# A change to a kernel

A Trainium2 kernel in raw Bass. Each change is traced through the code before it is run; then its result is given, and at the end why.

## The inputs

From the reference program:

~~~python
D_MODEL = 1024
BATCH = 1
SEQ = 256
DEPTH = 2
HEAD_DIM = 64
N_HEADS_A = 4
N_HEADS_B = 4
N_HEADS_C = 4
N_HEADS_D = 4
WA = N_HEADS_A * HEAD_DIM
WB = N_HEADS_B * HEAD_DIM
WC = N_HEADS_C * HEAD_DIM
WD = N_HEADS_D * HEAD_DIM
MIX_WIDTH = WA + WB + WC + WD
DIFF_HALF = HEAD_DIM // 2
Q_BLOCK = 128
MOBA_BLOCK = 256
MOBA_TOPK = 3
DSA_Q_RANK = 128
DSA_KV_RANK = 128
IDX_HEADS = 4
IDX_DIM = 64
DSA_TOPK_MAX = 256
T5_BUCKETS = 32
T5_MAX_DIST = 128
N_BIAS_HEADS = N_HEADS_A + N_HEADS_B + N_HEADS_D
D_FF = 2816
CONV_WIDTH = 3
EPS = 1e-6
NEG = -1e30
SPLIT_SIZES = (WA, WA, WA,
               WB, WB, WB,
               WC, WC, WC, N_HEADS_C, WC,
               DSA_Q_RANK, DSA_KV_RANK, IDX_DIM, IDX_HEADS)
IN_COLS = sum(SPLIT_SIZES)
kernel_name = "hybrid_parallel_heads_diff_moba_fox_dsa_convffn"
_drawn_inputs = setup_inputs
def setup_inputs(seed: int = 0) -> dict:
    key = jax.random.key(seed)
    ks = jax.random.split(key, 20)
    f32 = jnp.float32
    def nrm(k, shape, scale):
        return jax.random.normal(k, shape, f32) * scale
    return {
        "x": nrm(ks[0], (BATCH, SEQ, D_MODEL), 1.0),
        "c": nrm(ks[1], (BATCH, D_MODEL), 1.0),
        "w_ada": nrm(ks[2], (DEPTH, D_MODEL, 6 * D_MODEL), D_MODEL ** -0.5),
        "b_ada": nrm(ks[3], (DEPTH, 6 * D_MODEL), 0.02),
        "norm1_gain": 1.0 + nrm(ks[4], (DEPTH, D_MODEL), 0.02),
        "w_in": nrm(ks[5], (DEPTH, D_MODEL, IN_COLS), D_MODEL ** -0.5),
        "f_bias": 2.0 + nrm(ks[6], (DEPTH, N_HEADS_C), 0.5),
        "diff_lambda": nrm(ks[7], (DEPTH, 4, DIFF_HALF), 0.1),
        "diff_subln_gain": 1.0 + nrm(ks[8], (DEPTH, HEAD_DIM), 0.02),
        "w_dq_up": nrm(ks[9], (DEPTH, DSA_Q_RANK, WD), DSA_Q_RANK ** -0.5),
        "w_didx_q": nrm(ks[10], (DEPTH, DSA_Q_RANK, IDX_HEADS * IDX_DIM), DSA_Q_RANK ** -0.5),
        "w_dkv_up": nrm(ks[11], (DEPTH, DSA_KV_RANK, 2 * WD), DSA_KV_RANK ** -0.5),
        "w_out": nrm(ks[12], (DEPTH, MIX_WIDTH, D_MODEL), MIX_WIDTH ** -0.5),
        "t5_table": nrm(ks[13], (T5_BUCKETS, N_BIAS_HEADS), 0.5),
        "norm2_gain": 1.0 + nrm(ks[14], (DEPTH, D_MODEL), 0.02),
        "w_ffn_up": nrm(ks[15], (DEPTH, D_MODEL, 2 * D_FF), D_MODEL ** -0.5),
        "ffn_conv_w": nrm(ks[16], (DEPTH, CONV_WIDTH, 2 * D_FF), CONV_WIDTH ** -0.5),
        "ffn_conv_b": nrm(ks[17], (DEPTH, 2 * D_FF), 0.02),
        "w_ffn_down": nrm(ks[18], (DEPTH, D_FF, D_MODEL), D_FF ** -0.5),
        "final_gain": 1.0 + nrm(ks[19], (D_MODEL,), 0.02),
    }
def setup_inputs(seed=0):
    import zlib
    import numpy as np
    out = dict(_drawn_inputs(seed))
    spreads = {}
    factors = {'norm1_gain': 4.199,
     'diff_lambda': 3.941,
     'diff_subln_gain': 7.942,
     'norm2_gain': 2.919,
     'ffn_conv_b': 3.515,
     'final_gain': 2.887}
    for name, (base, spread) in spreads.items():
        noise = np.random.default_rng([zlib.crc32(name.encode()), seed]).standard_normal(out[name].shape)
        drawn = base * np.exp(spread * noise) if base else spread * noise
        out[name] = __import__('jax').numpy.asarray(drawn.astype(out[name].dtype))
    for name, factor in factors.items():
        out[name] = (out[name] * factor).astype(out[name].dtype)
    return out
~~~

## The kernel

This version passes the check below. Parts that the changes do not touch are left out, as marked.

~~~python
import math
from contextlib import ExitStack
import concourse.bass as bass
import numpy as np
from concourse import mybir
F32 = mybir.dt.float32
F32R = mybir.dt.float32r
ACT = mybir.ActivationFunctionType
ALU = mybir.AluOpType
AX = mybir.AxisListType
P = 128
EPS = 1e-6
BIG = 1e30
TAKEN = -3e38
D_MODEL, SEQ, DEPTH, D_FF = 1024, 256, 2, 2816
HEAD, HALF, HEADS = 64, 32, 4
GROUP = HEADS * HEAD
KT = D_MODEL // P
TT = SEQ // P
UC = 256
FT = D_FF // P
STEPS = FT // 2
BUCKETS, T5_MAX = 32, 128
TOPK = min(256, SEQ // 4)
C_FC = 9 * GROUP
IN_COLS = C_FC + HEADS + GROUP + 2 * P + HEAD + HEADS
TAIL = IN_COLS - C_FC
T_GC, T_LAT = HEADS, HEADS + GROUP
T_KIDX = T_LAT + 2 * P
T_WIDX = T_KIDX + HEAD
IN_UNITS = [("tail", 256, 256), ("tail", 512, TAIL - 512), ("tail", 0, 256)]
IN_UNITS += [(what, g, UC) for g in range(3) for what in "qkv"]
NI = len(IN_UNITS)
NO = D_MODEL // UC
PER_LAYER = NI + NO + 3 * STEPS
RAW = 3
MAPS = [(0, h, c) for h in range(4) for c in range(2)] + [(g, h, 0) for g in (1, 2, 3) for h in range(4)]
NM = len(MAPS)
SCALE = [HALF ** -0.5, HEAD ** -0.5, HEAD ** -0.5, HEAD ** -0.5]
V_BADA, V_N1, V_N2, V_CB = 0, 48, 56, 64
V_W0, V_W1 = 128, 128 + 2 * FT
V_W2, V_FIN = 256, 256 + 2 * FT
VROWS = [64 + 2 * FT, 4 * FT, 2 * FT + KT]
def bucket_rows():
    y = np.arange(384)
    dist = SEQ - 1 - y
    exact = BUCKETS // 2
    d = np.maximum(dist, 0)
    ratio = np.maximum(d, 1).astype(np.float32) / np.float32(exact)
    large = exact + (np.log(ratio) / np.float32(math.log(T5_MAX / exact)) * np.float32(BUCKETS - exact)).astype(np.int32)
    bucket = np.where(d < exact, d, np.minimum(large, BUCKETS - 1))
    rows = np.zeros((BUCKETS + 1, 384), np.float32)
    rows[bucket, y] = dist >= 0
    rows[BUCKETS] = dist < 0
    return rows
NA = 6 * D_MODEL // UC
SETUP_ADA = NA // 3
def mlp_ada(l, j):
    first = 6 + 2 * j
    return [("ada", l + 1, u) for u in range(first, first + 2)] if l + 1 < DEPTH and first < NA else []
def direct_units():
    units = [("ada", 0, u) for u in range(SETUP_ADA)]
    for l in range(DEPTH):
        for e in layer_schedule(l):
            if e[0] == "latents":
                units.append(("dsa", l, 0))
            elif e[0] == "ada":
                units.append(e)
            elif e[0] == "pair":
                units += [("ada", e[1], e[2]), ("ada", e[1], e[2] + 1)]
        for j in range(STEPS):
            units += mlp_ada(l, j)
    return units
def layer_schedule(l):
    s = []
    pairs = [("pair", 0, SETUP_ADA), ("pair", 0, SETUP_ADA + 2)] if l == 0 else []
    late = [("ada", 0, u) for u in range(SETUP_ADA + 4, NA)] if l == 0 else []
    pairs_next = [("pair", l + 1, 0), ("pair", l + 1, 2)] if l + 1 < DEPTH else []
    ahead = [("ada", l + 1, 4), ("ada", l + 1, 5)] if l + 1 < DEPTH else []
    summed = []
    choose = [("choose", r) for r in range(TOPK // 8)]
    scored, turned = [], []
    at = [0]
    def next_sum():
        nonlocal summed
        s.extend(("column",) + e[1:] for e in summed)
        summed = [late.pop(0)] if late else []
        s.extend(summed)
    def values(ms):
        for m in ms:
            s.append(("values", m))
            if m % 4 == 3:
                s.append(("heads", m // 4))
            if m == 7:
                s.append(("subln", 0))
            if m == 9:
                s.append(("subln_end", 0))
    def maps(n):
        nonlocal scored, turned
        for m in scored:
            s.append(("probs", m))
        values(turned)
        turned = scored
        scored = list(range(at[0], min(at[0] + n, NM)))
        at[0] += len(scored)
        for m in scored:
            s.append(("scores", m))
        for m in scored:
            s.append(("softmax", m))
    for i in range(NI):
        pair = pairs.pop(0) if i >= 1 and pairs else None
# ... lines 112 to 148 left out
    maps(0)
    s += [("unit", NI, 4, 6)]
    maps(0)
    s += [("unit", NI + 1, 4, 6), ("turn", 3), ("unit", NI + 2, 4, 6)]
    next_sum()
    assert not late and not summed
    for i in range(NI, NI + NO):
        s.append(("unit", i, 6 if i < NI + 3 else 0, KT))
        if i in (NI, NI + 2) and pairs_next:
            s += pairs_next[:1]
        if i in (NI + 1, NI + 3) and pairs_next:
            s.append(("pair_turn",) + pairs_next.pop(0)[1:])
        if i + RAW < NI + NO + 2:
            s.append(("split_hi", i + RAW))
        s.append(("resid", i - NI))
        if i > NI:
            s.append(("mean", i - NI - 1))
        if i + RAW < NI + NO + 2:
            s.append(("split_lo", i + RAW))
    s.append(("mean", NO - 1))
    return s + ahead
def trunk(nc, x, c, w_ada, b_ada, norm1_gain, w_in, f_bias, diff_lambda, diff_subln_gain, w_dq_up,
          w_didx_q, w_dkv_up, w_out, t5_table, norm2_gain, w_ffn_up, ffn_conv_w, ffn_conv_b,
          w_ffn_down, final_gain, buckets, out):
    DIRECT = direct_units()
    DSLOTS = 3
    direct_at = {u: a for a, u in enumerate(DIRECT)}
    schedules = [layer_schedule(l) for l in range(DEPTH)]
    lam_init = [0.8 - 0.6 * math.exp(-0.3 * l) for l in range(DEPTH)]
    with ExitStack() as ctx:
        def sb(name, shape, dt=F32):
            return ctx.enter_context(nc.sbuf_tensor(name, shape, dt))
        def sem(name):
            return ctx.enter_context(nc.semaphore(name))
        bank = [ctx.enter_context(nc.psum_tensor(f"bank{i}", [P, 512], F32)) for i in range(8)]
# ... lines 184 to 201 left out
        vec = sb("vec", [P, DEPTH, 384])
        mod = sb("mod", [P, DEPTH, 48])
        amp = sb("amp", [P, 2, KT])
        cond = sb("cond", [P, KT, 32])
        ada_row = sb("ada_row", [P, 512])
        ident = sb("ident", [P, P])
# ... lines 208 to 230 left out
        pair = sb("pair", [P, TT, 4, HEAD])
        half = sb("half", [P, 8])
        nrm = sb("nrm", [P, TT * HEADS])
        score = sb("score", [P, 3, P])
        toeplitz = nc.dram_tensor("toeplitz", (3 * HEADS, 384), F32, kind="Internal").ap()
# ... lines 236 to 251 left out
        FLIP_BANKS = [2, 3, 4, 5, 6, 2]
# ... lines 253 to 284 left out
        ada_summed = sem("ada_summed")
        ada_added = sem("ada_added")
        mod_ready = sem("mod_ready")
        mod_done = sem("mod_done")
        ada_rows = sem("ada_rows")
        ada_turned = sem("ada_turned")
# ... lines 291 to 324 left out
        o_read = sem("o_read")
# ... lines 326 to 346 left out
        def unit_no(l, i):
            return PER_LAYER * l + i
        def vector_rows(l, t):
            return 2 * FT if (l, t) == (1, 2) else VROWS[t]
        def wait_raw(eng, n):
            eng.wait_ge(raw_in[n % RAW], 16 * (n // RAW + 1))
        def wait_used(eng, a):
            if DIRECT[a][1:] in sum_no and DIRECT[a][0] == "ada":
                eng.wait_ge(ada_summed, sum_no[DIRECT[a][1:]] + 1)
            else:
                eng.wait_ge(direct_used, product_no[DIRECT[a]] + 1)
        def direct_value(a):
            return 16 * sum(3 if DIRECT[b][0] == "dsa" else 1 for b in range(a % DSLOTS, a + 1, DSLOTS))
        def unit_bank(i):
            return bank[i % 2 if i < NI else i - NI]
        def ada_no(l, u):
            return NA * l + u
        def pair_bank(l):
            return bank[7 if l == 0 else 6]
        def unit_width(i):
            return IN_UNITS[i][2] if i < NI else UC
        def unit_shape(i):
            return KT * unit_width(i)
        def summed_before(l, j):
            if j:
                return mlp_ada(l, j - 1)
            return [e for e in schedules[l][-2:] if e[0] == "ada"]
        pair_no, sum_no = {}, {}
        for u in range(0, SETUP_ADA, 2):
            pair_no[(0, u)] = len(pair_no)
        for l in range(DEPTH):
            for e in schedules[l] + [e for j in range(STEPS) for e in mlp_ada(l, j)]:
                if e[0] == "pair":
                    pair_no[e[1:]] = len(pair_no)
                elif e[0] == "ada":
                    sum_no[e[1:]] = len(sum_no)
        product_no = {}
        for e in DIRECT:
            if e[0] == "dsa" or e[1:] not in sum_no:
                product_no[e] = len(product_no)
        SC = HEADS + NM
# ... lines 388 to 393 left out
        NT = len(turn_order)
# ... lines 395 to 405 left out
        def wait_turned(eng, l, n, slack=0):
            kind, k = freed_by[n]
            if kind == "act":
                eng.wait_ge(pt_act, act_frees * l + k)
            elif kind == "dve":
                eng.wait_ge(pt_dve, dve_frees * l + k)
            else:
                eng.wait_ge(turn_lo, 4 * l + k + 1)
        block = ctx.enter_context(nc.Block())
        @block.sync
        def _(sp):
            def rows(t, first, src, n):
                sp.dma_start(rows_in[first:first + n, :, t, :], src.rearrange("l (r n) -> r l n", n=P)).then_inc(
                    rows_sem[min(t, 1)], 16)
            def load_direct(a):
                kind, l, u = DIRECT[a]
                if a >= DSLOTS:
                    wait_used(sp, a - DSLOTS)
                slot = direct[a % DSLOTS]
                if kind == "ada":
                    sp.dma_start(slot[:, :].rearrange("p (k n) -> p k n", k=KT),
                                 w_ada[l].rearrange("(k p) n -> p k n", p=P)[:, :, u * UC:(u + 1) * UC]).then_inc(
                        direct_in[a % DSLOTS], 16)
                else:
                    sp.dma_start(slot[:, 0:256], w_dq_up[l]).then_inc(direct_in[a % DSLOTS], 16)
                    sp.dma_start(slot[:, 256:512], w_didx_q[l]).then_inc(direct_in[a % DSLOTS], 16)
                    sp.dma_start(slot[:, 512:1024], w_dkv_up[l]).then_inc(direct_in[a % DSLOTS], 16)
# ... lines 433 to 446 left out
            def load_mlp(l, o, what, j):
                n = unit_no(l, NI + NO + o)
                sp.wait_ge(lo_done, n - RAW + 1)
                dst = raw[n % RAW]
                if what == "down":
                    src = w_ffn_down[l, j * UC:(j + 1) * UC, :].rearrange("(f p) n -> p f n", p=P)
                    dst = dst[:, :].rearrange("p (f n) -> p f n", f=2)
                else:
                    c0 = j * UC + (D_FF if what == "value" else 0)
                    src = w_ffn_up[l].rearrange("(k p) n -> p k n", p=P)[:, :, c0:c0 + UC]
                    dst = dst[:, :].rearrange("p (k n) -> p k n", k=KT)
                sp.dma_start(dst, src).then_inc(raw_in[n % RAW], 16)
# ... lines 459 to 492 left out
            for l in range(DEPTH):
# ... lines 494 to 502 left out
                    elif e[0] == "split_hi" and e[1] < NI + NO:
                        load_unit(l, e[1])
                load_mlp(l, 0, "gate", 0)
                load_mlp(l, 1, "value", 0)
                for j in range(STEPS - 1):
                    load_mlp(l, 3 * j + 2, "gate", j + 1)
                    for e in mlp_ada(l, j):
                        load_direct(direct_at[e])
                    load_mlp(l, 3 * j + 3, "value", j + 1)
                    load_mlp(l, 3 * j + 4, "down", j)
                load_mlp(l, 3 * STEPS - 1, "down", STEPS - 1)
                if l + 1 < DEPTH:
                    for i in range(RAW):
# ... lines 516 to 521 left out
        def _(pool):
# ... lines 523 to 528 left out
            nc.gpsimd.memset(ones[:, :], 1.0)
            nc.gpsimd.memset(half[:, :], 0.5).then_inc(consts, 1)
            pool.wait_ge(consts, 1)
            nc.gpsimd.affine_select(out=ident[:, :], in_=ident[:, :], compare_op=ALU.not_equal, fill=1.0, base=0,
# ... lines 533 to 537 left out
            def ada_sum(l, u):
# ... lines 539 to 541 left out
                nc.gpsimd.tensor_tensor(w[:, :].rearrange("p (k n) -> p k n", k=KT),
                                        w[:, :].rearrange("p (k n) -> p k n", k=KT),
                                        cond[:, :, 0:1].to_broadcast([P, KT, UC]), ALU.mult).then_inc(ada_added, 1)
                for step in range(1, 3):
                    pool.wait_ge(ada_added, 3 * n + step)
                    m = KT * UC >> step
                    nc.gpsimd.tensor_tensor(w[:, 0:m], w[:, 0:m], w[:, m:2 * m], ALU.add).then_inc(ada_added, 1)
                pool.wait_ge(ada_added, 3 * n + 3)
                pool.wait_ge(ada_turned, ada_no(l, u) - 1)
                half = slice((u % 2) * UC, (u % 2 + 1) * UC)
                nc.gpsimd.tensor_tensor(ada_row[:, half], w[:, 0:UC], w[:, UC:2 * UC], ALU.add).then_inc(ada_summed, 1)
            def inverse_root(n):
                pool.wait_ge(ms_inv, n + 1)
                nc.gpsimd.tensor_tensor(root[:, :], root[:, :], minus_half[:, :], ALU.pow).then_inc(rooted, 1)
            inverse_root(0)
            for l in range(DEPTH):
                if l:
                    inverse_root(2 * l)
                for e in schedules[l]:
                    if e[0] == "ada":
                        ada_sum(e[1], e[2])
                    elif e[0] == "latents_norm":
                        pool.wait_ge(lat_inv, l + 1)
                        nc.gpsimd.tensor_tensor(lat_ss[:, :], lat_ss[:, :], half[:, 0:4], ALU.pow).then_inc(lat_root, 1)
                    elif e[0] == "subln":
                        pool.wait_ge(sub_ss, l + 1)
                        nc.gpsimd.tensor_tensor(nrm[:, :], nrm[:, :], half[:, :], ALU.pow).then_inc(sub_root, 1)
                    elif e[0] == "forget":
                        pool.wait_ge(lf_ready, l + 1)
# ... lines 571 to 584 left out
                    elif e[0] == "softmax" and MAPS[e[1]][0] == 2:
# ... lines 586 to 592 left out
                        nc.gpsimd.tensor_tensor(own_bias[:, h, 1:3, :], score[:, 1:3, :],
                                                bias[:, 2 * HEADS + h, :].rearrange("p (b k) -> p b k", b=2),
                                                ALU.add).then_inc(own_ready, 1)
                inverse_root(2 * l + 1)
                for j in range(STEPS):
# ... lines 598 to 601 left out
        def _(pe):
            def product3(dst, lhs, rhs, first, last, check=False):
                (lh, ll), (rh, rl) = lhs, rhs
                pe.matmul(dst, lh, rh, start=first, stop=False, skip_group_check=check)
                pe.matmul(dst, lh, rl, start=False, stop=False, skip_group_check=check)
                return pe.matmul(dst, ll, rh, start=False, stop=last, skip_group_check=check)
            def ada(l, u):
                if (l, u) != (0, 0):
                    pe.wait_ge(mod_ready, ada_no(l, u))
                if l:
                    pe.wait_ge(o_read, 5 * l)
                for half in range(2):
                    a = direct_at[("ada", l, u + half)]
                    pe.wait_ge(direct_in[a % DSLOTS], direct_value(a))
                    w = direct[a % DSLOTS][:, :].rearrange("p (k n) -> p k n", k=KT)
                    for i in range(2):
                        for g in range(4):
                            k = 4 * i + g
                            mm = pe.matmul(pair_bank(l)[32 * g:32 * g + 32, half * UC:(half + 1) * UC], cond[:, k, :],
                                           w[:, k, :], start=(i == 0), stop=(i == 1))
                    mm.then_inc(direct_used, 1)
            def ada_turn(l, u):
                pe.wait_ge(ada_rows, pair_no[(l, u)] + 1)
                for ct in range(4):
                    mm = pe.transpose(pair_bank(l)[:, ct * P:(ct + 1) * P], ada_row[:, ct * P:(ct + 1) * P], ident[:, :])
                mm.then_inc(ada_turned, 2)
            def ada_column(l, u):
                pe.wait_ge(mod_ready, ada_no(l, u))
                pe.wait_ge(ada_summed, sum_no[(l, u)] + 1)
                for ct in range(2):
                    c0 = (u % 2) * UC + ct * P
                    mm = pe.matmul(bank[7][:, ct:ct + 1], ada_row[:, c0:c0 + P], ones[:, 0:1], start=True, stop=True)
                mm.then_inc(ada_turned, 1)
                turned[0] = ada_no(l, u) + 1
            turned = [SETUP_ADA]
            def mean_of(n, p):
                pe.wait_ge(squares, 4 * n + p + 1)
                if n and p == 0:
                    pe.wait_ge(mod_ready, turned[0])
                for k in (2 * p, 2 * p + 1):
                    for t in range(TT):
                        mm = pe.matmul(bank[7][:, t:t + 1], wide[:, k, t * P:(t + 1) * P], mean_w[:, :],
                                       start=(k == 0 and t == 0), stop=(k == KT - 1), skip_group_check=True)
                if p == KT // 2 - 1:
                    mm.then_inc(ms_ready, 1)
            def spread(n):
                for t in range(TT):
                    pe.wait_ge(diagonal_ready, TT * n + t + 1)
                    mm = pe.matmul(rstd[:, t * P:(t + 1) * P], ones[:, :], diagonal[:, t, :], start=True, stop=True,
                                   skip_group_check=True)
                mm.then_inc(rstd_ready, 1)
            def mean_square(n):
                for p in range(KT // 2):
                    mean_of(n, p)
                spread(n)
            def unit_product(l, i, bk, wait_act=None, k0=0, k1=KT):
# ... lines 658 to 663 left out
                for k in range(k0, k1):
                    for t in range(2):
                        if wait_act is not None and t == 0:
                            pe.wait_ge(act_lo_ready, wait_act + k + 1)
                        s = slice(t * P, (t + 1) * P)
# ... lines 669 to 676 left out
            def turn_rows(b, c0, l, t):
                n = vector_rows(l, t)
                return pe.transpose(bank[b][:, c0:c0 + n], rows_in[0:n, l, t, :], ident[0:n, 0:n])
            pe.wait_ge(consts, 2)
            pe.wait_ge(c_in, 16)
            pe.transpose(bank[0][:, 0:KT], c_rows[:, :], ident[0:KT, 0:KT]).then_inc(c_turned, 1)
            pe.wait_ge(table_in, 16 * 2)
            pe.wait_ge(tab_ready, 1)
# ... lines 685 to 705 left out
            ada_turn(0, 2)
            pe.wait_ge(mod_ready, 4)
            for p in range(KT // 2):
                mean_of(0, p)
# ... lines 710 to 713 left out
            ada_turn(0, 6)
            pe.wait_ge(mod_ready, 8)
            spread(0)
            pe.wait_ge(vec_in, 5)
            def scores(l, m):
                s = SC * l + HEADS + m
                g, h, comp = MAPS[m]
                if m < 2:
                    pe.wait_ge(idx_relu, HEADS * l + HEADS - 1 + m)
                else:
                    pe.wait_ge(low_ready, 2 * (NM * l + m - 2) + 2)
                p0, width = ((h % 2) * HEAD + comp * HALF, HALF) if g == 0 else ((h % 2) * HEAD, HEAD)
                q = qkT[p0:p0 + width, g, 0, h // 2, :]
                k = qkT[p0:p0 + width, g, 1, h // 2, :]
                pe.matmul(bank[2 + s % 2][:, 0:P], q[:, 0:P], k[:, 0:P], start=True, stop=True)
                pe.matmul(bank[2 + s % 2][:, P:3 * P], q[:, P:2 * P], k, start=True, stop=True).then_inc(s_ready, 1)
            for l in range(DEPTH):
# ... lines 731 to 733 left out
                for e in schedules[l]:
# ... lines 735 to 749 left out
                    elif st == "pair":
                        ada(e[1], e[2])
                    elif st == "pair_turn":
                        ada_turn(e[1], e[2])
                        turned[0] = ada_no(e[1], e[2] + 2)
                    elif st == "column":
                        ada_column(e[1], e[2])
                    elif st == "flip":
                        pe.wait_ge(bias_in, 16)
                        pe.wait_ge(consts, 3)
                        for n, b in enumerate(FLIP_BANKS):
                            if n >= 5:
                                pe.wait_ge(flip_read, n - 4)
# ... lines 763 to 802 left out
                    elif st == "forget_up":
                        pe.wait_ge(lf_ready, l + 1)
                        pe.wait_ge(mod_ready, turned[0])
                        lf = fz[:, 3, :].rearrange("p (t h) -> p t h", t=TT)
                        pe.matmul(bank[7][:, 128:132], upto[:, 0:P], lf[:, 0, :], start=True, stop=True)
# ... lines 808 to 830 left out
                    elif st == "values":
# ... lines 832 to 834 left out
                        if slot == 0 and quad > 0:
                            pe.wait_ge(o_read, 5 * l + quad)
                        pt = probT[i % 3]
                        o = bank[6][:, :].rearrange("p (t s d) -> p t s d", t=TT, s=4)
# ... lines 839 to 852 left out
                down = [bank[3 + ct // 2][:, (ct % 2) * SEQ:(ct % 2 + 1) * SEQ] for ct in range(KT)]
                def up(j, which):
                    o = 0 if j == 0 and which == 0 else 1 if j == 0 else 3 * j - 1 + which
                    if j > 0:
                        pe.wait_ge(conv_read, 2 * (STEPS * l + j - 1) + which + 1)
                    mm = unit_product(l, NI + NO + o, bank[which], KT * (norm + 1) if j == 0 and which == 0 else None)
                    mm.then_inc(unit_used, 1)
                def down_product(j):
                    o = 3 * j + 4 if j < STEPS - 1 else 3 * STEPS - 1
                    n = unit_no(l, NI + NO + o)
                    pe.wait_ge(lo_done, n + 1)
                    pe.wait_ge(mlp_lo_ready, STEPS * l + j + 1)
                    wh = w_hi[n % RAW][:, :].rearrange("p (f n) -> p f n", f=2)
                    wl = w_lo[n % RAW][:, :].rearrange("p (f n) -> p f n", f=2)
                    for ct in range(KT):
                        for f in range(2):
                            s = slice(ct * P, (ct + 1) * P)
                            mm = product3(down[ct], (wh[:, f, s], wl[:, f, s]), (mlp_hi[:, f, :], mlp_lo[:, f, :]),
                                          j == 0 and f == 0 and ct % 2 == 0, j == STEPS - 1 and f == 1, True)
                        if j == STEPS - 1 and ct in (1, 3, 5):
                            mm.then_inc(down_ready, 1)
                    mm.then_inc(unit_used, 1)
                for j in range(STEPS):
                    for which in range(2):
                        up(j, which)
                        for e in summed_before(l, j)[which:which + 1]:
                            ada_column(e[1], e[2])
                    if j > 0:
                        down_product(j - 1)
                down_product(STEPS - 1)
            mean_square(2 * DEPTH)
            for t in range(TT):
                for q in range(2):
                    pe.wait_ge(fin_ready, 4 * (q + 1))
                    for k in range(4):
                        mm = pe.transpose(bank[2 * t + q][:, k * P:(k + 1) * P], wide[:, 4 * q + k, t * P:(t + 1) * P],
# ... lines 889 to 891 left out
        def _(act):
            def split_hi(n, width=UC):
                wait_raw(act, n)
                if n >= RAW:
                    act.wait_ge(unit_used, n - RAW + 1)
                nc.scalar.activation(w_hi[n % RAW][:, 0:KT * width], raw[n % RAW][:, 0:KT * width],
                                     ACT.Copy).then_inc(hi_done, 1)
            def squares_of(n):
                for p in range(KT // 2):
                    act.wait_ge(x_new, 4 * n + p + 1)
                    nc.scalar.activation(wide[:, 2 * p:2 * p + 2, :], xT[:, 2 * p:2 * p + 2, :], ACT.Square).then_inc(
                        squares, 1)
            def take_rows(l, u):
                wait_used(act, direct_at[("ada", l, u)])
                wait_used(act, direct_at[("ada", l, u + 1)])
                nc.scalar.activation(ada_row[:, :], pair_bank(l)[:, :], ACT.Copy).then_inc(ada_rows, 1)
            def modulated(n, l, shift):
                for k in range(KT):
                    act.wait_ge(scaled, KT * n + k + 1)
                    nc.scalar.activation(act_hi[:, k, :], wide[:, k, :], ACT.Identity,
                                         bias=mod[:, l, shift + k:shift + k + 1]).then_inc(act_hi_ready, 1)
            act.wait_ge(c_turned, 1)
            nc.scalar.activation(cond[:, :, :], bank[0][:, 0:KT].unsqueeze(2).to_broadcast([P, KT, 32]),
                                 ACT.Silu).then_inc(cond_ready, 1)
            act.wait_ge(diag_up, 1)
            nc.scalar.activation(diag[:, :], bank[6][0:3 * HEADS, 0:384], ACT.Copy, scale=-1.0).then_inc(diag_ready, 1)
            act.wait_ge(vec_turned, 1)
            nc.scalar.activation(vec[:, :, 0:VROWS[0]], bank[1][:, 0:DEPTH * P].rearrange(
                "p (l r) -> p l r", l=DEPTH)[:, :, 0:VROWS[0]], ACT.Copy).then_inc(vec_in, 1)
            take_rows(0, 0)
            squares_of(0)
            act.wait_ge(vec_turned, 2)
            for l in range(DEPTH):
                for t in (1, 2):
                    n, c0 = vector_rows(l, t), P * (2 * l + t - 1)
                    nc.scalar.activation(vec[:, l, P * t:P * t + n], bank[0][:, c0:c0 + n], ACT.Copy).then_inc(vec_in, 1)
            take_rows(0, 2)
            take_rows(0, 4)
# ... lines 930 to 933 left out
            for l in range(DEPTH):
# ... lines 935 to 939 left out
                for e in schedules[l]:
# ... lines 941 to 943 left out
                    elif st == "flip":
                        for n, b in enumerate(FLIP_BANKS):
                            act.wait_ge(flip_ready, n + 1)
                            nc.scalar.activation(bias[:, 2 * n:2 * n + 2, :],
                                                 bank[b][:, :].rearrange("p (h k) -> p h k", h=2), ACT.Copy).then_inc(
                                flip_read, 1)
                    elif st == "pair_turn":
                        take_rows(e[1], e[2])
                    elif st == "evac":
# ... lines 953 to 955 left out
                        if kind == "tail":
                            nc.scalar.activation(tail[:, :, g:g + width], src, ACT.Copy).then_inc(in_read, 1)
                        elif kind == "v":
                            nc.scalar.activation(v_sb[:, g, :, :], src, ACT.Copy).then_inc(in_read, 1)
# ... lines 960 to 1015 left out
                    elif st == "probs":
                        n = turn_no[("probs", i)]
                        if n % 2 == 0:
# ... lines 1019 to 1021 left out
                            nc.scalar.activation(probT[i % 3], bank[4][:, 0:384].rearrange("p (b q) -> p b q", b=3),
                                                 ACT.Copy).then_inc(pt_act, 1)
                    elif st == "turn":
                        n = turn_no[("turn", i, 0)]
                        act.wait_ge(t_ready, NT * l + n + 1)
                        act.wait_ge(unit_used, unit_no(l, NI))
                        nc.scalar.activation(act_hi[:, 2 * i:2 * i + 2, :],
                                             bank[4 + n % 2][:, :].rearrange("p (w t) -> p w t", w=2),
                                             ACT.Copy).then_inc(turn_hi, 1)
                    elif st == "resid":
                        act.wait_ge(x_new, 4 * (2 * l + 1) + i + 1)
# ... lines 1033 to 1036 left out
                modulated(2 * l + 1, l, 3 * KT)
                def last_tap(j, which):
                    o = which if j == 0 else 3 * j - 1 + which
                    act.wait_ge(unit_used, first + o + 1)
                    if j > 0:
                        act.wait_ge(prod_done, STEPS * l + j)
                    for f in range(2):
                        ch = which * FT + 2 * j + f
                        nc.scalar.activation(conv[:, which, f, :], bank[which][:, f * SEQ:(f + 1) * SEQ], ACT.Identity,
                                             scale=vec[:, l, V_W2 + ch:V_W2 + ch + 1],
                                             bias=vec[:, l, V_CB + ch:V_CB + ch + 1]).then_inc(tap_ready, 1)
                for j in range(STEPS):
                    if j < STEPS - 1:
                        split_hi(first + 3 * j + 2)
                    last_tap(j, 0)
                    if j < STEPS - 1:
                        split_hi(first + 3 * j + 3)
                    last_tap(j, 1)
                    act.wait_ge(conv_read, 2 * (STEPS * l + j) + 1)
                    nc.scalar.activation(silu, conv[:, 0, :, :], ACT.Silu).then_inc(silu_ready, 1)
                    split_hi(first + (3 * j + 4 if j < STEPS - 1 else 3 * STEPS - 1))
                    act.wait_ge(prod_done, STEPS * l + j + 1)
                    if j > 0:
                        act.wait_ge(unit_used, first + 3 * j + 2)
                    nc.scalar.activation(mlp_hi[:, :, :], prod, ACT.Copy).then_inc(mlp_hi_ready, 1)
                if l + 1 < DEPTH:
                    for i in range(2):
                        split_hi(unit_no(l + 1, i), unit_width(i))
            squares_of(2 * DEPTH)
            for t in range(TT):
                for q in range(2):
                    act.wait_ge(finT_ready, 2 * t + q + 1)
                    nc.scalar.activation(x_tok[:, t, 512 * q:512 * q + 512], bank[2 * t + q][:, :],
                                         ACT.Copy).then_inc(out_part, 1)
        @block.vector
        def _(dve):
            count = [0]
            def own(ins):
                count[0] += 1
                ins.then_inc(dve_own, 1)
                dve.wait_ge(dve_own, count[0])
            def split_lo(n, width=UC):
                dve.wait_ge(hi_done, n + 1)
                s = slice(0, KT * width)
                nc.vector.tensor_tensor(w_lo[n % RAW][:, s], raw[n % RAW][:, s], w_hi[n % RAW][:, s].bitcast(F32),
                                        ALU.subtract).then_inc(lo_done, 1)
            def inverse(n):
                dve.wait_ge(ms_ready, n + 1)
                nc.vector.tensor_scalar(root[:, :], bank[7][:, 0:TT], EPS, None, ALU.add).then_inc(ms_inv, 1)
                dve.wait_ge(rooted, n + 1)
                for t in range(TT):
                    nc.vector.tensor_scalar(diagonal[:, t, :], ident[:, :], root[:, t:t + 1], None,
                                            ALU.mult).then_inc(diagonal_ready, 1)
            def modulated(n, l, which):
                dve.wait_ge(rstd_ready, n + 1)
                shift = 3 * KT * which
                def low_half(k):
                    dve.wait_ge(act_hi_ready, KT * n + k + 1)
                    nc.vector.scalar_tensor_tensor(act_lo[:, k, :], wide[:, k, :], mod[:, l, shift + k:shift + k + 1],
                                                   act_hi[:, k, :].bitcast(F32), ALU.add, ALU.subtract).then_inc(
                        act_lo_ready, 1)
                for k in range(KT):
                    nc.vector.scalar_tensor_tensor(wide[:, k, :], xT[:, k, :], amp[:, which, k:k + 1], rstd,
                                                   ALU.mult, ALU.mult).then_inc(scaled, 1)
                    if k >= 2:
                        low_half(k - 2)
                low_half(KT - 2)
                low_half(KT - 1)
            def residual(l, gate, p, src):
                for k in range(2):
                    kt = 2 * p + k
                    ins = nc.vector.scalar_tensor_tensor(xT[:, kt, :], src[:, k * SEQ:(k + 1) * SEQ],
                                                         mod[:, l, gate * KT + kt:gate * KT + kt + 1], xT[:, kt, :],
                                                         ALU.mult, ALU.add)
                ins.then_inc(x_new, 1)
            def take_mod(l, u):
                n = ada_no(l, u + 2)
                dve.wait_ge(ada_turned, n)
                s = slice(2 * u, 2 * u + 4)
                nc.vector.tensor_reduce(mod[:, l, s], pair_bank(l)[:, :].rearrange("p (c g r) -> p c g r", g=4, r=32)[:, :, :, 0],
                                        AX.X, ALU.add).then_inc(mod_ready, 2)
                dve.wait_ge(mod_ready, n)
                nc.vector.tensor_tensor(mod[:, l, s], mod[:, l, s], vec[:, l, V_BADA + 2 * u:V_BADA + 2 * u + 4],
                                        ALU.add).then_inc(mod_done, 1)
            def take_column(l, u):
                dve.wait_ge(ada_turned, ada_no(l, u + 1))
                nc.vector.tensor_tensor(mod[:, l, 2 * u:2 * u + 2], bank[7][:, 0:2],
                                        vec[:, l, V_BADA + 2 * u:V_BADA + 2 * u + 2], ALU.add).then_inc(mod_ready, 1)
            def wait_mod(n):
                dve.wait_ge(mod_ready, n)
                dve.wait_ge(mod_done, sum(ada_no(*p) < n for p in pair_no))
            def amplitudes(l, which):
                v = V_N2 if which else V_N1
                own(nc.vector.scalar_tensor_tensor(amp[:, which, :], mod[:, l, KT * (3 * which + 1):KT * (3 * which + 2)],
                                                   1.0, vec[:, l, v:v + KT], ALU.add, ALU.mult))
# ... lines 1132 to 1139 left out
            own(nc.vector.tensor_tensor(lam_pr[:, :, :], lam_in[:, :, 0::2, :].rearrange("p l a d -> p (l a) d"),
                                        lam_in[:, :, 1::2, :].rearrange("p l a d -> p (l a) d"), ALU.mult))
            nc.vector.tensor_reduce(lam_ex[:, :], lam_pr[:, :, :], AX.X, ALU.add).then_inc(lam_sem, 1)
            for l in range(DEPTH):
                nc.vector.tensor_scalar(gain64[:, l, :], gain64[:, l, :], 1.0 - lam_init[l], None, ALU.mult)
# ... lines 1145 to 1156 left out
            for l in range(DEPTH):
# ... lines 1158 to 1164 left out
                for e in schedules[l]:
                    st, i = e[0], e[1]
                    if st == "split_lo":
                        split_lo(unit_no(l, i), unit_width(i))
                    elif st == "pair_turn":
                        take_mod(e[1], e[2])
                    elif st == "column":
                        take_column(e[1], e[2])
                    elif st == "latents_norm":
                        dve.wait_ge(in_read, NI * l + 2)
                        for t in range(TT):
                            for w in range(2):
                                src = tail[:, t, T_LAT + w * P:T_LAT + (w + 1) * P]
                                last = nc.vector.tensor_tensor_reduce(latn[:, t, w, :], src, src, 1.0, 0.0, ALU.mult,
# ... lines 1179 to 1201 left out
                    elif st == "index":
                        for h in (i,):
# ... lines 1204 to 1206 left out
                            for t, b in ((0, slice(0, 1)), (1, slice(1, 3))):
# ... lines 1208 to 1211 left out
                                else:
                                    nc.vector.scalar_tensor_tensor(score[:, b, :], relu[h % 2][:, b, :], w,
                                                                   score[:, b, :], ALU.mult, ALU.add).then_inc(idx_acc, 1)
                    elif st == "choose":
                        if i == 0:
# ... lines 1217 to 1304 left out
                modulated(2 * l + 1, l, 1)
                def taps(j, which):
                    dve.wait_ge(tap_ready, 4 * (STEPS * l + j) + 2 * which + 2)
                    for tap, lag in ((V_W1, 1), (V_W0, 2)):
                        for f in range(2):
                            ch = which * FT + 2 * j + f
                            dst = conv[:, which, f, lag:SEQ]
                            ins = nc.vector.scalar_tensor_tensor(
                                dst, bank[which][:, f * SEQ:(f + 1) * SEQ - lag], vec[:, l, tap + ch:tap + ch + 1], dst,
                                ALU.mult, ALU.add)
                            if lag == 1:
                                ins.then_inc(dve_own, 1)
                                count[0] += 1
                        if lag == 1:
                            dve.wait_ge(dve_own, count[0])
                    ins.then_inc(conv_read, 1)
                for j in range(STEPS):
                    if j < STEPS - 1:
                        split_lo(first + 3 * j + 2)
                    taps(j, 0)
                    if j < STEPS - 1:
                        split_lo(first + 3 * j + 3)
                    taps(j, 1)
                    for e in summed_before(l, j):
                        take_column(e[1], e[2])
                    dve.wait_ge(silu_ready, STEPS * l + j + 1)
                    dve.wait_ge(conv_read, 2 * (STEPS * l + j) + 2)
                    nc.vector.tensor_tensor(prod, silu, conv[:, 1, :, :], ALU.mult).then_inc(prod_done, 1)
                    split_lo(first + (3 * j + 4 if j < STEPS - 1 else 3 * STEPS - 1))
                    dve.wait_ge(mlp_hi_ready, STEPS * l + j + 1)
                    nc.vector.tensor_tensor(mlp_lo[:, :, :], prod, mlp_hi[:, :, :].bitcast(F32),
                                            ALU.subtract).then_inc(mlp_lo_ready, 1)
                if l + 1 < DEPTH:
                    split_lo(unit_no(l + 1, 0), unit_width(0))
                for p in range(KT // 2):
                    if p < 3:
                        dve.wait_ge(down_ready, 3 * l + p + 1)
                    else:
                        dve.wait_ge(unit_used, unit_no(l + 1, 0))
# ... lines 1344 to 1351 left out
def kernel(**inputs):
# ... lines 1353 to 1360 left out
    args = [nc.dram_tensor(n, a.shape, mybir.dt.from_np(a.dtype), kind="ExternalInput").ap() for n, a in arrays.items()]
    args.append(nc.dram_tensor("out_0", (1, SEQ, D_MODEL), F32, kind="ExternalOutput").ap())
# ... lines 1363 to 1366 left out
~~~

## The check

Each version is built for the chip and then run in the instruction-level simulator with its race detector on. The run must end, and the outputs must be finite and agree with the reference within bounds. A version can fail by a data race, a semaphore race, a deadlock, NaN or inf, wrong values, a read of memory that it has not written, or a refusal by the build. The simulator fills memory that was never written with NaN and refuses most reads of bytes that still belong to an earlier tile. The race detector takes semaphore waits and drains, with what follows from them, as order. Queue order serves between TensorE's matmuls and transposes, except in the row-tile case below; on another engine it does not order a compute instruction's write after an earlier compute instruction's read, whatever the distance. It also counts as data races, when nothing orders them, two engines on one PSUM bank and 32-partition quadrant, reads included; two matmuls from different row tiles of one tiling mode into one bank and quadrant; and two Pool instructions in which different Q7 cores both read or both write the same 16 partitions, the cores being counted from each operand's start partition. A wait on an engine's compute instruction covers its earlier compute instructions. Most reads of SBUF or PSUM bytes last written under another tensor's name are refused, padding included.

## Change 1, to the kernel above

~~~diff
--- before.py
+++ after.py
@@ -55,8 +55,10 @@
     return rows
 NA = 6 * D_MODEL // UC
 SETUP_ADA = NA // 3
+def mlp_pair(l, j):
+    return [("pair", l + 1, 2)] if l + 1 < DEPTH and j == 0 else []
 def mlp_ada(l, j):
-    first = 6 + 2 * j
+    first = 4 + 2 * j
     return [("ada", l + 1, u) for u in range(first, first + 2)] if l + 1 < DEPTH and first < NA else []
 def direct_units():
     units = [("ada", 0, u) for u in range(SETUP_ADA)]
@@ -69,23 +71,25 @@
             elif e[0] == "pair":
                 units += [("ada", e[1], e[2]), ("ada", e[1], e[2] + 1)]
         for j in range(STEPS):
+            for e in mlp_pair(l, j):
+                units += [("ada", e[1], e[2]), ("ada", e[1], e[2] + 1)]
             units += mlp_ada(l, j)
     return units
 def layer_schedule(l):
     s = []
     pairs = [("pair", 0, SETUP_ADA), ("pair", 0, SETUP_ADA + 2)] if l == 0 else []
     late = [("ada", 0, u) for u in range(SETUP_ADA + 4, NA)] if l == 0 else []
-    pairs_next = [("pair", l + 1, 0), ("pair", l + 1, 2)] if l + 1 < DEPTH else []
-    ahead = [("ada", l + 1, 4), ("ada", l + 1, 5)] if l + 1 < DEPTH else []
     summed = []
     choose = [("choose", r) for r in range(TOPK // 8)]
     scored, turned = [], []
     at = [0]
     def next_sum():
-        nonlocal summed
-        s.extend(("column",) + e[1:] for e in summed)
-        summed = [late.pop(0)] if late else []
-        s.extend(summed)
+        if len(summed) == 2 or not late:
+            s.extend(("column",) + e[1:] for e in summed[:1 if late else 2])
+            del summed[:1 if late else 2]
+        if late:
+            summed.append(late.pop(0))
+            s.append(summed[-1])
     def values(ms):
         for m in ms:
             s.append(("values", m))
@@ -152,12 +156,12 @@
     s += [("unit", NI + 1, 4, 6), ("turn", 3), ("unit", NI + 2, 4, 6)]
     next_sum()
     assert not late and not summed
+    if l + 1 < DEPTH:
+        s.append(("pair", l + 1, 0))
     for i in range(NI, NI + NO):
         s.append(("unit", i, 6 if i < NI + 3 else 0, KT))
-        if i in (NI, NI + 2) and pairs_next:
-            s += pairs_next[:1]
-        if i in (NI + 1, NI + 3) and pairs_next:
-            s.append(("pair_turn",) + pairs_next.pop(0)[1:])
+        if i == NI and l + 1 < DEPTH:
+            s.append(("pair_turn", l + 1, 0))
         if i + RAW < NI + NO + 2:
             s.append(("split_hi", i + RAW))
         s.append(("resid", i - NI))
@@ -166,7 +170,7 @@
         if i + RAW < NI + NO + 2:
             s.append(("split_lo", i + RAW))
     s.append(("mean", NO - 1))
-    return s + ahead
+    return s
 def trunk(nc, x, c, w_ada, b_ada, norm1_gain, w_in, f_bias, diff_lambda, diff_subln_gain, w_dq_up,
           w_didx_q, w_dkv_up, w_out, t5_table, norm2_gain, w_ffn_up, ffn_conv_w, ffn_conv_b,
           w_ffn_down, final_gain, buckets, out):
@@ -361,21 +365,15 @@
             return bank[i % 2 if i < NI else i - NI]
         def ada_no(l, u):
             return NA * l + u
-        def pair_bank(l):
-            return bank[7 if l == 0 else 6]
         def unit_width(i):
             return IN_UNITS[i][2] if i < NI else UC
         def unit_shape(i):
             return KT * unit_width(i)
-        def summed_before(l, j):
-            if j:
-                return mlp_ada(l, j - 1)
-            return [e for e in schedules[l][-2:] if e[0] == "ada"]
         pair_no, sum_no = {}, {}
         for u in range(0, SETUP_ADA, 2):
             pair_no[(0, u)] = len(pair_no)
         for l in range(DEPTH):
-            for e in schedules[l] + [e for j in range(STEPS) for e in mlp_ada(l, j)]:
+            for e in schedules[l] + [e for j in range(STEPS) for e in mlp_pair(l, j) + mlp_ada(l, j)]:
                 if e[0] == "pair":
                     pair_no[e[1:]] = len(pair_no)
                 elif e[0] == "ada":
@@ -506,6 +504,9 @@
                 load_mlp(l, 1, "value", 0)
                 for j in range(STEPS - 1):
                     load_mlp(l, 3 * j + 2, "gate", j + 1)
+                    for e in mlp_pair(l, j):
+                        load_direct(direct_at[("ada", e[1], e[2])])
+                        load_direct(direct_at[("ada", e[1], e[2] + 1)])
                     for e in mlp_ada(l, j):
                         load_direct(direct_at[e])
                     load_mlp(l, 3 * j + 3, "value", j + 1)
@@ -608,8 +609,6 @@
             def ada(l, u):
                 if (l, u) != (0, 0):
                     pe.wait_ge(mod_ready, ada_no(l, u))
-                if l:
-                    pe.wait_ge(o_read, 5 * l)
                 for half in range(2):
                     a = direct_at[("ada", l, u + half)]
                     pe.wait_ge(direct_in[a % DSLOTS], direct_value(a))
@@ -617,22 +616,22 @@
                     for i in range(2):
                         for g in range(4):
                             k = 4 * i + g
-                            mm = pe.matmul(pair_bank(l)[32 * g:32 * g + 32, half * UC:(half + 1) * UC], cond[:, k, :],
+                            mm = pe.matmul(bank[7][32 * g:32 * g + 32, half * UC:(half + 1) * UC], cond[:, k, :],
                                            w[:, k, :], start=(i == 0), stop=(i == 1))
                     mm.then_inc(direct_used, 1)
             def ada_turn(l, u):
                 pe.wait_ge(ada_rows, pair_no[(l, u)] + 1)
                 for ct in range(4):
-                    mm = pe.transpose(pair_bank(l)[:, ct * P:(ct + 1) * P], ada_row[:, ct * P:(ct + 1) * P], ident[:, :])
+                    mm = pe.transpose(bank[7][:, ct * P:(ct + 1) * P], ada_row[:, ct * P:(ct + 1) * P], ident[:, :])
                 mm.then_inc(ada_turned, 2)
-            def ada_column(l, u):
+            def ada_columns(l, u, n):
                 pe.wait_ge(mod_ready, ada_no(l, u))
-                pe.wait_ge(ada_summed, sum_no[(l, u)] + 1)
-                for ct in range(2):
+                pe.wait_ge(ada_summed, sum_no[(l, u)] + n)
+                for ct in range(2 * n):
                     c0 = (u % 2) * UC + ct * P
                     mm = pe.matmul(bank[7][:, ct:ct + 1], ada_row[:, c0:c0 + P], ones[:, 0:1], start=True, stop=True)
-                mm.then_inc(ada_turned, 1)
-                turned[0] = ada_no(l, u) + 1
+                mm.then_inc(ada_turned, n)
+                turned[0] = ada_no(l, u + n)
             turned = [SETUP_ADA]
             def mean_of(n, p):
                 pe.wait_ge(squares, 4 * n + p + 1)
@@ -753,7 +752,7 @@
                         ada_turn(e[1], e[2])
                         turned[0] = ada_no(e[1], e[2] + 2)
                     elif st == "column":
-                        ada_column(e[1], e[2])
+                        ada_columns(e[1], e[2], 1)
                     elif st == "flip":
                         pe.wait_ge(bias_in, 16)
                         pe.wait_ge(consts, 3)
@@ -873,12 +872,16 @@
                             mm.then_inc(down_ready, 1)
                     mm.then_inc(unit_used, 1)
                 for j in range(STEPS):
-                    for which in range(2):
-                        up(j, which)
-                        for e in summed_before(l, j)[which:which + 1]:
-                            ada_column(e[1], e[2])
+                    up(j, 0)
+                    for e in mlp_pair(l, j):
+                        ada(e[1], e[2])
+                    up(j, 1)
+                    for e in mlp_pair(l, j):
+                        ada_turn(e[1], e[2])
                     if j > 0:
                         down_product(j - 1)
+                        for e in mlp_ada(l, j - 1)[:1]:
+                            ada_columns(e[1], e[2], 2)
                 down_product(STEPS - 1)
             mean_square(2 * DEPTH)
             for t in range(TT):
@@ -904,7 +907,7 @@
             def take_rows(l, u):
                 wait_used(act, direct_at[("ada", l, u)])
                 wait_used(act, direct_at[("ada", l, u + 1)])
-                nc.scalar.activation(ada_row[:, :], pair_bank(l)[:, :], ACT.Copy).then_inc(ada_rows, 1)
+                nc.scalar.activation(ada_row[:, :], bank[7][:, :], ACT.Copy).then_inc(ada_rows, 1)
             def modulated(n, l, shift):
                 for k in range(KT):
                     act.wait_ge(scaled, KT * n + k + 1)
@@ -1049,6 +1052,8 @@
                     if j < STEPS - 1:
                         split_hi(first + 3 * j + 2)
                     last_tap(j, 0)
+                    for e in mlp_pair(l, j):
+                        take_rows(e[1], e[2])
                     if j < STEPS - 1:
                         split_hi(first + 3 * j + 3)
                     last_tap(j, 1)
@@ -1113,15 +1118,15 @@
                 n = ada_no(l, u + 2)
                 dve.wait_ge(ada_turned, n)
                 s = slice(2 * u, 2 * u + 4)
-                nc.vector.tensor_reduce(mod[:, l, s], pair_bank(l)[:, :].rearrange("p (c g r) -> p c g r", g=4, r=32)[:, :, :, 0],
+                nc.vector.tensor_reduce(mod[:, l, s], bank[7][:, :].rearrange("p (c g r) -> p c g r", g=4, r=32)[:, :, :, 0],
                                         AX.X, ALU.add).then_inc(mod_ready, 2)
                 dve.wait_ge(mod_ready, n)
                 nc.vector.tensor_tensor(mod[:, l, s], mod[:, l, s], vec[:, l, V_BADA + 2 * u:V_BADA + 2 * u + 4],
                                         ALU.add).then_inc(mod_done, 1)
-            def take_column(l, u):
-                dve.wait_ge(ada_turned, ada_no(l, u + 1))
-                nc.vector.tensor_tensor(mod[:, l, 2 * u:2 * u + 2], bank[7][:, 0:2],
-                                        vec[:, l, V_BADA + 2 * u:V_BADA + 2 * u + 2], ALU.add).then_inc(mod_ready, 1)
+            def take_columns(l, u, n):
+                dve.wait_ge(ada_turned, ada_no(l, u + n))
+                nc.vector.tensor_tensor(mod[:, l, 2 * u:2 * (u + n)], bank[7][:, 0:2 * n],
+                                        vec[:, l, V_BADA + 2 * u:V_BADA + 2 * (u + n)], ALU.add).then_inc(mod_ready, n)
             def wait_mod(n):
                 dve.wait_ge(mod_ready, n)
                 dve.wait_ge(mod_done, sum(ada_no(*p) < n for p in pair_no))
@@ -1169,7 +1174,7 @@
                     elif st == "pair_turn":
                         take_mod(e[1], e[2])
                     elif st == "column":
-                        take_column(e[1], e[2])
+                        take_columns(e[1], e[2], 1)
                     elif st == "latents_norm":
                         dve.wait_ge(in_read, NI * l + 2)
                         for t in range(TT):
@@ -1325,8 +1330,8 @@
                     if j < STEPS - 1:
                         split_lo(first + 3 * j + 3)
                     taps(j, 1)
-                    for e in summed_before(l, j):
-                        take_column(e[1], e[2])
+                    for e in mlp_pair(l, j):
+                        take_mod(e[1], e[2])
                     dve.wait_ge(silu_ready, STEPS * l + j + 1)
                     dve.wait_ge(conv_read, 2 * (STEPS * l + j) + 2)
                     nc.vector.tensor_tensor(prod, silu, conv[:, 1, :, :], ALU.mult).then_inc(prod_done, 1)
@@ -1334,6 +1339,8 @@
                     dve.wait_ge(mlp_hi_ready, STEPS * l + j + 1)
                     nc.vector.tensor_tensor(mlp_lo[:, :, :], prod, mlp_hi[:, :, :].bitcast(F32),
                                             ALU.subtract).then_inc(mlp_lo_ready, 1)
+                    for e in mlp_ada(l, j - 1)[:1] if j else []:
+                        take_columns(e[1], e[2], 2)
                 if l + 1 < DEPTH:
                     split_lo(unit_no(l + 1, 0), unit_width(0))
                 for p in range(KT // 2):
~~~

### Trace

1. Hunks in order.
- `mlp_pair` is new: `("pair", l+1, 2)` at j=0. `mlp_ada` starts at 4 instead of 6. `direct_units` lists the MLP pair's two loads before `mlp_ada`.
- `layer_schedule`: `pairs_next` and `ahead` go. `next_sum` lags the columns by two sums. `("pair", l+1, 0)` stands before unit NI, and its `pair_turn` after that unit.
- `pair_bank` goes, so all pairs use bank 7. `summed_before` goes. `sum_no` and `pair_no` follow the new order.
- SP loads the MLP pair at j=0.
- PE: the `o_read` wait leaves `ada`. `ada_columns` takes n units. The MLP loop is reordered.
- ACT: `take_rows` in the MLP, from bank 7. DVE: `take_columns` (n units) and `take_mod` in the MLP.

2. Constants. NA = 24, SETUP_ADA = 8, STEPS = 11. The late units are 12..23, and the layer-1 pairs are now (1,0) and (1,2). `mlp_ada(0, j)` gives (1,4),(1,5) at j=0 and (1,22),(1,23) at j=9; at j=10 first = 24 and the list is empty. SP's loop covers j = 0..9, so every listed unit is loaded.

3. `next_sum` by hand. Calls 1 and 2 emit ada 12 and ada 13. Call 3 emits column 12 and ada 14. Call 12 emits column 21 and ada 23. Call 13 finds `late` empty and emits columns 22 and 23. The old version also needed 13 calls to empty both lists, so the assert holds with the same calls. `del summed[...]` and `append` mutate the list, so losing `nonlocal` is harmless. For l=1 every call emits nothing.

4. Can Pool overwrite a half of `ada_row` before its column is read? `pool.wait_ge(ada_turned, ada_no(l, u) - 1)`: ada 14 waits for 13, which column 12 supplies. Ada 13 waits for 12, the value after the turn of (0,10). Column 12 stands just ahead of ada 14, and its own waits (`mod_ready` 12, the sum of 12) point backwards in the schedule, so no cycle forms. Columns 22 and 23 both use `bank[7][:, 0:2]`; column 23 waits for `mod_ready` 23, which DVE raises when it takes column 22.

5. Pair (1,0) in bank 7. The removed wait was `o_read`, which guarded bank 6, and the pair no longer writes that bank. The guard needed now is against column 23: `pe.wait_ge(mod_ready, ada_no(l, u))` is 24, raised only by the DVE read of that column. The forget sums in `bank[7][:, 128:132]` belong to attention; by this place `("turn", 3)` and the first output-unit parts have been issued. Their readers are in lines left out.

6. Rows of (1,0). ACT's `take_rows` waits for `direct_used` of both halves, which PE raises after columns 22 and 23 have read `ada_row`; that covers the overwrite of `ada_row`. PE turns after `ada_rows`, and `ada_turned` becomes 26. DVE reads bank 7 and raises `mod_ready` to 26. The following `mean_of(n, 0)` waits for `turned[0]` = `ada_no(1, 2)` = 26. The mean therefore starts after the pair is read.

7. Could bank 6 now be hit early, because the `o_read` wait left `ada`? Its next writer is `down_product(0)`, in the MLP, behind `mlp_lo_ready`. That chain passes through the residual, the second norm and `modulated`, which consume the attention output evacuated from bank 6. Closed by that data dependence.

8. Pair (1,2) in the MLP. PE issues `up(0, 0)`, `ada(1, 2)`, `up(0, 1)`, `ada_turn(1, 2)`. `ada` waits for `mod_ready` 26, already reached. Who may still read bank 7? `inverse` reads the mean before `spread`, and `rstd`, whose bank is not printed, is read by DVE in `modulated`. `up(0, 0)` takes `wait_act`, so PE waits on `act_lo_ready` for k = 7. `low_half(7)` follows every read of `rstd` on DVE, and a wait on it covers the earlier ones. If `rstd` is in bank 7, that wait still closes the question.

9. ACT side: `take_rows(1, 2)` stands after `last_tap(0, 0)` and waits for `direct_used`, after which PE leaves bank 7 alone until `ada_rows`. `up(0, 1)` writes bank 1. The turn raises `ada_turned` to 28 and DVE's `take_mod` waits for `ada_no(1, 4)` = 28. ACT needs nothing from DVE's `take_mod`, and PE needs nothing from ACT's `last_tap(0, 1)` to issue the turn. No cycle.

10. SP slots. The order is (0,23),(1,0),(1,1),(1,2),(1,3),(1,4),(1,5). Load (1,2) waits for the sum of (0,23); (1,3) and (1,4) for the products of (1,0) and (1,1); (1,5) for the first product of (1,2). SP stalls there until PE has passed `up(0, 0)`. That needs offset 0, and offsets 0 and 1 were loaded before the loop; the loads of (1,2),(1,3) precede the stall. ACT's `split_hi(first + 3)` needs SP beyond it, but comes after `take_rows`, and PE does not depend on it for `ada` or the turn. The DMA completion values use `direct_value` with the same DIRECT order.

11. Columns in the MLP. At j=1, `ada_columns(1, 4, 2)` waits for `mod_ready` 28 and `sum_no + 2`, the sum of (1,5), since those numbers are consecutive. It reads columns 0..511 of `ada_row` and writes `bank[7][:, 0:4]`; `ada_turned` becomes 30. DVE waits for 30, writes `mod[:, 1, 8:12]` and raises `mod_ready` to 30. The next columns wait for 30. Pool's ada 6 waits for 29 and ada 7 for 30, and only the jump to 30 meets either. The wait for ada 4 is 27, met at 28. Pool's MLP loop is left out.

12. Middle and end, for a hang. At j=2 the load of (1,9) waits for the sum of (1,6), which waits for columns (4,5) at PE's j=1. PE's j=1 needs offsets 2, 3 and 4, loaded in SP's j=0. At j=9 the load of (1,23) waits for the sum of (1,20), hence columns (18,19) at PE's j=8, whose units SP loaded by j=7. At j=10, PE and DVE handle `mlp_ada(0, 9)`, units 22 and 23: `mod_ready` is 48 and `turned[0]` is 48. Layer 1's first mean waits for exactly that value.

13. Numbers elsewhere. `product_no` puts (1,0)..(1,3) before layer 1's dsa entry, which is PE's order. `pair_no` gives (1,0)=6 and (1,2)=7, the order of ACT's increments. `mod_done` counts eight pairs as before. `mod` of layer 1 is complete before its first use.

14. Operand legality. The four column matmuls are each start and stop on one column. A start clears written bits, not data, in the bank (the Trainium skill's PSUM page), so the neighbours' finished columns stay. `ada` has K = 128, with the same row tile throughout. `down` accumulates in banks 3..6, untouched by bank 7 starts. DVE has one PSUM input in `take_columns`.

15. Weighing. No fault follows from the printed lines. The riskiest access is the write of all of bank 7 by `ada(1, 2)` in the MLP; it is closed by the `act_lo_ready` waits inside `up(0, 0)` and by `mod_ready` 26. What remains open is left-out code that may have leaned on the old lag of the columns or on the order of SP's schedule loads. The forecast is a pass.

Verdict before the run: it passes the check (chance of passing: 82 in 100).

### Result

The version passed the check.

## Why change 1 passed

A near version deadlocked:

~~~text
DeadlockException: Deadlock detected!
simulate(): machine quiescent with 47 timeline(s) still parked — deadlock:
  core 0 I-172: parked on SemWait { wait: SyncWait { sync_type: semaphore, id: 133, ant_name: Some("ada_summed"), wait_mode: sem_ge_imm, wait_value: Some(13), wait_reg: None }, receive_overhead_ns: 0 }
  core 0 I-2397: parked on SemWait { wait: SyncWait { sync_type: semaphore, id: 103, ant_name: Some("direct_in0"), wait_mode: sem_ge_imm, wait_value: Some(208), wait_reg: None }, receive_overhead_ns: 29 }
[cut]
~~~

From that version to this one:

~~~diff
--- before.py
+++ after.py
@@ -57,5 +57,5 @@
 SETUP_ADA = NA // 3
 def mlp_pair(l, j):
-    return [("pair", l + 1, 2 * j)] if l + 1 < DEPTH and j < 2 else []
+    return [("pair", l + 1, 2)] if l + 1 < DEPTH and j == 0 else []
 def mlp_ada(l, j):
     first = 4 + 2 * j
@@ -157,6 +157,10 @@
     next_sum()
     assert not late and not summed
+    if l + 1 < DEPTH:
+        s.append(("pair", l + 1, 0))
     for i in range(NI, NI + NO):
         s.append(("unit", i, 6 if i < NI + 3 else 0, KT))
+        if i == NI and l + 1 < DEPTH:
+            s.append(("pair_turn", l + 1, 0))
         if i + RAW < NI + NO + 2:
             s.append(("split_hi", i + RAW))
~~~

The place that could most easily have broken is the ring of three `direct` slots.

A load waits until the unit three places earlier is consumed. Pool's last add for (1,4) waits on `ada_turned, ada_no(l, u) - 1`, which is 27. Only the turn of pair (1,2) lifts that semaphore from 26 to 28. So both loads of (1,2) and (1,3) must not depend on the sum of (1,4). This rule comes from the code.

In the near version `mlp_pair` gave (1,0) at j=0 and (1,2) at j=1. The order was (1,0),(1,1),(1,4),(1,5),(1,2),(1,3), so (1,3) needed the slot of (1,4). That sum needed the turn, and the turn needed (1,3).

The message fits: `ada_summed` 13 is `sum_no` 12 plus 1, the sum of (1,4). `direct_in0` 208 is 11 loads by position 30, plus 2 extra if the three-part dsa load used slot 0. The engines are not named; the waiters are likely SP and PE.

Here `s.append(("pair", l + 1, 0))` moves the first pair ahead, and `return [("pair", l + 1, 2)] if l + 1 < DEPTH and j == 0 else []` lists (1,2),(1,3) before (1,4). Those loads wait only on the sum of (0,23) and the product of (1,0).

The trace in hindsight. The forecast was right. Step 10 decided it: it lists the slot order and shows (1,2) and (1,3) waiting on (0,23) and (1,0). Step 11 adds the other half, "27, met at 28". Step 12 carries the ring through to (1,23).



Steps 5, 7 and 11 rested partly on left-out readers of bank 7, the left-out attention chain and Pool's MLP loop. Step 3 did not need the left-out schedule: the version before passed the same assert, which took as many `next_sum` calls, and the change leaves the calls alone. The pass settles these doubts under the checker only; a chip was not run.

To carry over. When loads sharing a few slots are reordered, follow each load to the consumer it waits on, and check that this consumer's own semaphore threshold is not raised only by work needing that same load.
